# Memory cross-attention: a third key batch staged ahead in an attention buffer, with chunk numbering shortened to match

A Trainium2 kernel in raw Bass, reviewed for correctness before it was run.

## The reference

~~~python
import jax, jax.numpy as jnp
from jax import lax
import numpy as np
D_MODEL = 1024
BATCH = 1
SEQ = 256
DEPTH = 2
DEC_BATCH = 8
DEC_SEQ = 8
PAST_LEN = 2048
PAGE_SIZE = 128
N_MIXERS = 2
N_LAYERS_A = (DEPTH + 1) // 2
N_LAYERS_B = DEPTH // 2
A_HEADS = 8
A_KEY = 128
A_VAL = D_MODEL // A_HEADS
B_HEADS = 4
B_KEY = D_MODEL // 2 // B_HEADS
B_VAL = D_MODEL // B_HEADS
B_GATE_RANK = 16
B_GATE_NORMALIZER = 16.0
CHUNK = 16
MEM_LEN = 256
X_HEADS = 4
X_HEAD_DIM = D_MODEL // X_HEADS
N_EXPERTS = 16
N_GROUPS = 4
EXPERTS_PER_GROUP = N_EXPERTS // N_GROUPS
TOP_K = 2
D_EXPERT = 512
DN_ALPHA = (2 * DEPTH) ** 0.25
DN_BETA = (8 * DEPTH) ** -0.25
LN_EPS = 1e-5
RMS_EPS = 1e-6
A_IN = 2 * A_HEADS * A_KEY + A_HEADS * A_VAL + D_MODEL
B_IN = 2 * B_HEADS * B_KEY + B_HEADS * B_VAL + D_MODEL + B_GATE_RANK
kernel_name = "hgrn2_gla_memxattn_grouped_moe_step"
F32 = jnp.float32
def chunked_gated_linear_attention(q, k, v, g, s0):
    B, T, H, K = q.shape
    V = v.shape[-1]
    c = min(CHUNK, T)
    n = -(-T // c)
    pad = n * c - T
    if pad:
        pw = ((0, 0), (0, pad), (0, 0), (0, 0))
        q, k, v, g = (jnp.pad(a, pw) for a in (q, k, v, g))
    qc = q.reshape(B, n, c, H, K).transpose(0, 1, 3, 2, 4)
    kc = k.reshape(B, n, c, H, K).transpose(0, 1, 3, 2, 4)
    gc = g.reshape(B, n, c, H, K).transpose(0, 1, 3, 2, 4)
    vc = v.reshape(B, n, c, H, V).transpose(0, 1, 3, 2, 4)
    b = jnp.cumsum(gc, axis=3)
    b_mid = b[:, :, :, c // 2:c // 2 + 1, :]
    scores = jnp.einsum('bnhik,bnhjk->bnhij', qc * jnp.exp(b - b_mid), kc * jnp.exp(b_mid - b))
    causal = jnp.tril(jnp.ones((c, c), dtype=bool))
    scores = jnp.where(causal, scores, 0.0)
    o_intra = jnp.einsum('bnhij,bnhjv->bnhiv', scores, vc)
    q_inter = qc * jnp.exp(b)
    b_last = b[:, :, :, -1, :]
    k_state = kc * jnp.exp(b_last[:, :, :, None, :] - b)
    def step(S, inp):
        q_i, k_i, v_i, bl = inp
        o = jnp.einsum('bhck,bhkv->bhcv', q_i, S)
        S = jnp.exp(bl)[..., None] * S + jnp.einsum('bhck,bhcv->bhkv', k_i, v_i)
        return S, o
    S, o_inter = lax.scan(step, s0,
                          (jnp.moveaxis(q_inter, 1, 0), jnp.moveaxis(k_state, 1, 0),
                           jnp.moveaxis(vc, 1, 0), jnp.moveaxis(b_last, 1, 0)))
    o = o_intra + jnp.moveaxis(o_inter, 0, 1)
    o = o.transpose(0, 1, 3, 2, 4).reshape(B, n * c, H, V)[:, :T]
    return o, S
def gated_rmsnorm(o, gate, gain):
    o = o * lax.rsqrt(jnp.mean(o * o, axis=-1, keepdims=True) + RMS_EPS)
    return o * gain.astype(F32) * jax.nn.silu(gate.astype(F32))
def hgrn2_mixer(x, s0, w_in, lb, norm_g, w_out):
    B, T, _ = x.shape
    hk = A_HEADS * A_KEY
    proj = x @ w_in
    q, f, i, gate = jnp.split(proj, [hk, 2 * hk, 2 * hk + A_HEADS * A_VAL], axis=-1)
    q = jax.nn.silu(q.astype(F32)).reshape(B, T, A_HEADS, A_KEY) * (A_KEY ** -0.5)
    fg = lb + (1.0 - lb) * jax.nn.sigmoid(f.astype(F32))
    k = (1.0 - fg).reshape(B, T, A_HEADS, A_KEY)
    logf = jnp.log(fg).reshape(B, T, A_HEADS, A_KEY)
    v = i.astype(F32).reshape(B, T, A_HEADS, A_VAL)
    o, s = chunked_gated_linear_attention(q, k, v, logf, s0.astype(F32))
    o = gated_rmsnorm(o, gate.reshape(B, T, A_HEADS, A_VAL), norm_g)
    return o.reshape(B, T, A_HEADS * A_VAL).astype(x.dtype) @ w_out, s.astype(s0.dtype)
def gla_mixer(x, s0, w_in, w_gk2, b_gk2, norm_g, w_out):
    B, T, _ = x.shape
    hk = B_HEADS * B_KEY
    hv = B_HEADS * B_VAL
    proj = x @ w_in
    q, k, v, gate, lr = jnp.split(proj, [hk, 2 * hk, 2 * hk + hv, 2 * hk + hv + D_MODEL], axis=-1)
    gk = jax.nn.log_sigmoid((lr @ w_gk2 + b_gk2).astype(F32)) / B_GATE_NORMALIZER
    q = q.astype(F32).reshape(B, T, B_HEADS, B_KEY) * (B_KEY ** -0.5)
    k = k.astype(F32).reshape(B, T, B_HEADS, B_KEY)
    v = v.astype(F32).reshape(B, T, B_HEADS, B_VAL)
    o, s = chunked_gated_linear_attention(q, k, v, gk.reshape(B, T, B_HEADS, B_KEY), s0.astype(F32))
    o = gated_rmsnorm(o, gate.reshape(B, T, B_HEADS, B_VAL), norm_g)
    return o.reshape(B, T, hv).astype(x.dtype) @ w_out, s.astype(s0.dtype)
def memory_kv(mem, w_kv):
    B, M, _ = mem.shape
    kv = (mem @ w_kv).reshape(B, M, 2, X_HEADS, X_HEAD_DIM)
    return kv[:, :, 0], kv[:, :, 1]
def memory_cross_attention(x, mem_k, mem_v, w_q, w_o):
    B, T, _ = x.shape
    q = (x @ w_q).reshape(B, T, X_HEADS, X_HEAD_DIM)
    s = jnp.einsum('bthd,bmhd->bhtm', q, mem_k).astype(F32) * (X_HEAD_DIM ** -0.5)
    p = jax.nn.softmax(s, axis=-1).astype(x.dtype)
    o = jnp.einsum('bhtm,bmhd->bthd', p, mem_v).reshape(B, T, D_MODEL)
    return o @ w_o
def grouped_moe(x, router_w, router_bias, w_gate, w_up, w_down):
    scores = jax.nn.sigmoid((x @ router_w).astype(F32))
    sel = scores + router_bias.astype(F32)
    grouped = sel.reshape(*sel.shape[:-1], N_GROUPS, EXPERTS_PER_GROUP)
    group_score = lax.top_k(grouped, TOP_K)[0].sum(-1)
    best = jnp.argmax(group_score, axis=-1)
    in_group = (jnp.arange(N_EXPERTS) // EXPERTS_PER_GROUP) == best[..., None]
    _, idx = lax.top_k(jnp.where(in_group, sel, -jnp.inf), TOP_K)
    w = jnp.take_along_axis(scores, idx, axis=-1)
    w = w / jnp.sum(w, axis=-1, keepdims=True)
    combine = jnp.sum(jax.nn.one_hot(idx, N_EXPERTS, dtype=F32) * w[..., None], axis=-2)
    y = jnp.zeros(x.shape, F32)
    for e in range(N_EXPERTS):
        h = jax.nn.silu(x @ w_gate[e]) * (x @ w_up[e])
        y = y + combine[..., e:e + 1] * (h @ w_down[e]).astype(F32)
    return y.astype(x.dtype)
def post_norm(x, h, g, b):
    z = (DN_ALPHA * x + h).astype(F32)
    mu = jnp.mean(z, axis=-1, keepdims=True)
    var = jnp.mean(jnp.square(z - mu), axis=-1, keepdims=True)
    z = (z - mu) * lax.rsqrt(var + LN_EPS)
    return (z * g.astype(F32) + b.astype(F32)).astype(x.dtype)
def setup_inputs(seed: int = 0) -> dict:
    key = jax.random.key(seed)
    ks = iter(jax.random.split(key, 32))
    def nrm(shape, scale):
        return jax.random.normal(next(ks), shape, F32) * scale
    D = D_MODEL
    return {
        "x_prompt": nrm((BATCH, SEQ, D), 1.0),
        "x_sample": nrm((DEC_BATCH, DEC_SEQ, D), 1.0),
        "state_hgrn": nrm((N_LAYERS_A, DEC_BATCH, A_HEADS, A_KEY, A_VAL), 0.5),
        "state_gla": nrm((N_LAYERS_B, DEC_BATCH, B_HEADS, B_KEY, B_VAL), 1.0),
        "cache_mem_k": nrm((DEPTH, DEC_BATCH, MEM_LEN, X_HEADS, X_HEAD_DIM), 1.0),
        "cache_mem_v": nrm((DEPTH, DEC_BATCH, MEM_LEN, X_HEADS, X_HEAD_DIM), 1.0),
        "mem_prompt": nrm((BATCH, MEM_LEN, D), 1.0),
        "hgrn_w_in": nrm((N_LAYERS_A, D, A_IN), D ** -0.5),
        "hgrn_lb_logits": nrm((DEPTH + 1, A_HEADS * A_KEY), 0.1),
        "hgrn_norm_g": 1.0 + nrm((N_LAYERS_A, A_VAL), 0.02),
        "hgrn_w_out": nrm((N_LAYERS_A, A_HEADS * A_VAL, D), DN_BETA * (A_HEADS * A_VAL) ** -0.5),
        "gla_w_in": nrm((N_LAYERS_B, D, B_IN), D ** -0.5),
        "gla_w_gk2": nrm((N_LAYERS_B, B_GATE_RANK, B_HEADS * B_KEY), B_GATE_RANK ** -0.5),
        "gla_b_gk2": nrm((N_LAYERS_B, B_HEADS * B_KEY), 0.02),
        "gla_norm_g": 1.0 + nrm((N_LAYERS_B, B_VAL), 0.02),
        "gla_w_out": nrm((N_LAYERS_B, B_HEADS * B_VAL, D), DN_BETA * (B_HEADS * B_VAL) ** -0.5),
        "xattn_w_q": nrm((DEPTH, D, D), D ** -0.5),
        "xattn_w_kv": nrm((DEPTH, D, 2 * D), D ** -0.5),
        "xattn_w_o": nrm((DEPTH, D, D), DN_BETA * D ** -0.5),
        "router_w": nrm((D, N_EXPERTS), D ** -0.5),
        "router_bias": nrm((N_EXPERTS,), 0.01),
        "moe_w_gate": nrm((DEPTH, N_EXPERTS, D, D_EXPERT), D ** -0.5),
        "moe_w_up": nrm((DEPTH, N_EXPERTS, D, D_EXPERT), D ** -0.5),
        "moe_w_down": nrm((DEPTH, N_EXPERTS, D_EXPERT, D), DN_BETA * D_EXPERT ** -0.5),
        "ln_g": 1.0 + nrm((DEPTH, 3, D), 0.02),
        "ln_b": nrm((DEPTH, 3, D), 0.02),
    }
def reference(x_prompt, x_sample, state_hgrn, state_gla, cache_mem_k, cache_mem_v, mem_prompt,
              hgrn_w_in, hgrn_lb_logits, hgrn_norm_g, hgrn_w_out,
              gla_w_in, gla_w_gk2, gla_b_gk2, gla_norm_g, gla_w_out,
              xattn_w_q, xattn_w_kv, xattn_w_o,
              router_w, router_bias, moe_w_gate, moe_w_up, moe_w_down,
              ln_g, ln_b):
    lb_all = jnp.cumsum(jax.nn.softmax(hgrn_lb_logits.astype(F32), axis=0), axis=0)
    def run_trunk(x, states_a, states_b, mem_ks, mem_vs):
        new_a, new_b = [], []
        for l in range(DEPTH):
            j = l // N_MIXERS
            if l % N_MIXERS == 0:
                h, s = hgrn2_mixer(x, states_a[j], hgrn_w_in[j], lb_all[l], hgrn_norm_g[j], hgrn_w_out[j])
                new_a.append(s)
            else:
                h, s = gla_mixer(x, states_b[j], gla_w_in[j], gla_w_gk2[j], gla_b_gk2[j],
                                 gla_norm_g[j], gla_w_out[j])
                new_b.append(s)
            x = post_norm(x, h, ln_g[l, 0], ln_b[l, 0])
            c = memory_cross_attention(x, mem_ks[l], mem_vs[l], xattn_w_q[l], xattn_w_o[l])
            x = post_norm(x, c, ln_g[l, 1], ln_b[l, 1])
            m = grouped_moe(x, router_w, router_bias, moe_w_gate[l], moe_w_up[l], moe_w_down[l])
            x = post_norm(x, m, ln_g[l, 2], ln_b[l, 2])
        return x, jnp.stack(new_a), jnp.stack(new_b)
    pkv = [memory_kv(mem_prompt, xattn_w_kv[l]) for l in range(DEPTH)]
    mem_k_prompt = jnp.stack([kv[0] for kv in pkv])
    mem_v_prompt = jnp.stack([kv[1] for kv in pkv])
    za = jnp.zeros((N_LAYERS_A, BATCH, A_HEADS, A_KEY, A_VAL), x_prompt.dtype)
    zb = jnp.zeros((N_LAYERS_B, BATCH, B_HEADS, B_KEY, B_VAL), x_prompt.dtype)
    y_prompt, state_hgrn_prompt, state_gla_prompt = run_trunk(x_prompt, za, zb, mem_k_prompt, mem_v_prompt)
    y_sample, state_hgrn_sample, state_gla_sample = run_trunk(x_sample, state_hgrn, state_gla,
                                                              cache_mem_k, cache_mem_v)
    return (y_prompt, y_sample, state_hgrn_prompt, state_gla_prompt, mem_k_prompt, mem_v_prompt,
            state_hgrn_sample, state_gla_sample)
_drawn_inputs = setup_inputs
def setup_inputs(seed=0):
    import zlib
    import numpy as np
    out = dict(_drawn_inputs(seed))
    spreads = {}
    factors = {'hgrn_norm_g': 3.232, 'gla_b_gk2': 6.455, 'gla_norm_g': 8.0}
    for name, (base, spread) in spreads.items():
        noise = np.random.default_rng([zlib.crc32(name.encode()), seed]).standard_normal(out[name].shape)
        drawn = base * np.exp(spread * noise) if base else spread * noise
        out[name] = __import__('jax').numpy.asarray(drawn.astype(out[name].dtype))
    for name, factor in factors.items():
        out[name] = (out[name] * factor).astype(out[name].dtype)
    return out
~~~

## The kernel before

This version passed the check below.

Parts that the change does not touch are left out, as marked.

~~~python
from contextlib import ExitStack
import concourse.bass as bass
from concourse import mybir
F32 = mybir.dt.float32
F32R = mybir.dt.float32r
I32 = mybir.dt.int32
U32 = mybir.dt.uint32
ACT = mybir.ActivationFunctionType
ALU = mybir.AluOpType
AX_X = mybir.AxisListType.X
P = 128
D = 1024
KT = D // P
LAYERS = 2
PROMPT = 256
SAMPLES, SAMPLE_T = 8, 8
NT = PROMPT + SAMPLES * SAMPLE_T
TILES = 3
CH = 16
NCH = PROMPT // CH
MEM = 256
XH = 4
EXPERTS, GROUPS, EPG = 16, 4, 4
F = 512
ALPHA = (2 * LAYERS) ** 0.25
LN_EPS, RMS_EPS = 1e-5, 1e-6
GATE_NORM = 16.0
BIG = 1e30
NR, NH = 4, 3
NB = 512
GCH = 24
KV_BLOCKS = (4, 4)
IN_BLOCKS = (8, 6)
BLOCKS0 = KV_BLOCKS[0] + IN_BLOCKS[0] + 6
BLOCKS1 = BLOCKS0 + KV_BLOCKS[1] + IN_BLOCKS[1] + 6
MOE_ORDER = []
for _e in range(EPG):
    MOE_ORDER += [("gate", _e, 0), ("gate", _e, 1), ("up", _e, 0), ("up", _e, 1)]
    if _e:
        MOE_ORDER += [("down", _e - 1, 0), ("down", _e - 1, 1)]
MOE_ORDER += [("down", EPG - 1, 0), ("down", EPG - 1, 1)]
GU_LAST = [MOE_ORDER.index(("up", e, 1)) for e in range(EPG)]
T_AFTER = {GU_LAST[1] - 2: 0, GU_LAST[1] + 4: 1, GU_LAST[2] + 4: 2, GU_LAST[3] + 1: 3}
MR, MH = 8, 4
SIDE = {5: ("own", 0), 15: ("ix", 0), 20: ("t", 0), 21: ("t", 1)}
PICK_AFTER = 13
NORM_AFTER = (8, 10)
TAKE_AFTER = 22
NO_ROW = 1000.0
def mixer_shape(l):
    return (8, 128, 1, 1.0) if l == 0 else (4, 256, 2, 1.0 / GATE_NORM)
def first_block(l):
    return KV_BLOCKS[0] if l == 0 else BLOCKS0 + KV_BLOCKS[1]
def kv_outs(l):
    return 16 * (KV_BLOCKS[0] + l * KV_BLOCKS[1]) // 2
def block_kind(l, n):
    kinds = [("f", 2), ("v", 2), ("q", 2), ("gate", 2)] if l == 0 else [("v", 2), ("k", 1), ("q", 1), ("gate", 2)]
    for kind, count in kinds:
        if n < count:
            return kind, n
        n -= count
BATCHES = 1 + SAMPLES
EARLY = 2
KEYS = BATCHES - EARLY
KV_CHUNKS = KEYS + 2
CHUNKS0 = 2 * BLOCKS0 + KV_CHUNKS
CHUNKS1 = 2 * BLOCKS1 + 2 * KV_CHUNKS
def chunk_no(db):
    k = 2 * db
    for l in range(LAYERS):
        if db >= first_block(l) + IN_BLOCKS[l] + 4:
            k += KV_CHUNKS
    return k
def keys_no(l):
    return chunk_no(first_block(l) + IN_BLOCKS[l] + 3) + 2
def in_end(l):
    return chunk_no(first_block(l) + IN_BLOCKS[l])
def us_done(l, h):
    return 2 * h if l == 0 else 16 + 4 * h
def states_all(l, b):
    return sum(len(range(b, mixer_shape(i)[0], 3)) for i in range(l + 1))
def states_no(l, h):
    return (states_all(0, h % 3) if l else 0) + h // 3 + 1
def split_limit(db):
    l = 0 if db < BLOCKS0 else 1
    if db < first_block(l) + IN_BLOCKS[l]:
        return in_end(l) + 1
    ends = sorted([keys_no(0), CHUNKS0, keys_no(1), CHUNKS1])
    return next(end for end in ends if chunk_no(max(db, 0)) < end)
def slot_of(k):
    return (k - CHUNKS0) % NR if k < CHUNKS0 else (k - CHUNKS1) % NR
def hi_slot(k):
    return k % NH if k < CHUNKS0 else (k - CHUNKS0) % NH
def dense_loads(r, last):
    return sum(1 for k in range(last) if slot_of(k) == r)
def loads_of(k):
    return dense_loads(slot_of(k), k + 1)
def moe_loads_of(l, j):
    r = j % MR
    return (dense_loads(r, CHUNKS0 if l == 0 else CHUNKS1) if r < NR else 0) + j // MR + 1
X_ROWS = ((0, 1), (2, 3, 4), (5, 6, 7), ())
SIDES = 4
KT_SLOTS = 5
def side_start(i):
    return 4 if isinstance(i, int) and i == 0 else i * SIDES + 5
def key_copies(l, n, s):
    return 2 * (BATCHES * l + n) + s // 2 + 1
KEY_BANKS = {2: (0, 1, 2, 3), 3: (0, 1, 2, 3), 4: (4, 5, 2, 3), 5: (0, 1, 6, 7), 6: (4, 5, 6, 7), 7: (0, 1, 6, 7), 8: (4, 5, 6, 7)}
def key_before(n, s):
# ... lines 110 to 112 left out
EARLY_BANKS = (4, 7, 5, 4, 7, 5, 4, 6)
# ... lines 114 to 138 left out
def decoder_step(nc, a):
    with ExitStack() as ctx:
        def sb(name, shape, dt=F32):
            return ctx.enter_context(nc.sbuf_tensor(name, shape, dt))
        def sem(name):
            return ctx.enter_context(nc.semaphore(name))
        with nc.sbuf_tensor("raw", [P, NR, 4, NB], F32) as raw:
            pass
        w_lo = sb("w_lo", [P, NR, 4, NB], F32R)
        with nc.sbuf_tensor("hi_raw", [P, NH, 4, NB], F32) as hi_raw:
            pass
        w_hi = sb("w_hi", [P, NH, 4, NB], F32R)
        x = sb("x", [P, TILES, D])
        xt_hi = sb("xt_hi", [P, KT, TILES * P], F32R)
# ... lines 153 to 193 left out
        x_next = [nc.dram_tensor(f"x_next_{part}", (rows, D), F32, kind="Internal").ap() for part, rows in (("prompt", PROMPT), ("sample", NT - PROMPT))]
        x_rows_out = [nc.dram_tensor(f"x_rows_{l}", (1 + NT, D), F32, kind="Internal").ap() for l in range(LAYERS)]
        mem_rows_kept = [nc.dram_tensor(f"mem_rows_kept_{part}", (P, KT, MEM), F32, kind="Internal").ap() for part in ("hi", "lo")]
        ps = ctx.enter_context(nc.psum_tensor("ps", [P, 8, 512], F32))
        def stage(name, tensors):
            with ExitStack() as s:
                return {k: s.enter_context(nc.sbuf_tensor(f"{name}_{k}", shape, dt)) for k, (shape, dt) in tensors.items()}
# ... lines 201 to 205 left out
        for l in range(LAYERS):
            H, V, VB, _ = mixer_shape(l)
# ... lines 208 to 231 left out
            st_mix.append(m)
        st_att = stage("att", {
            "q": ([P, 8, PROMPT], F32), "qs": ([P, 8, SAMPLES, 32], F32), "kt": ([P, KT_SLOTS, 8, MEM], F32),
            "p": ([P, 4, XH, MEM], F32), "pt": ([P, 2, XH, PROMPT], F32), "pts": ([P, 2, 2, XH, P], F32), "rows": ([P, 2, D], F32),
            "mx": ([P, 4, XH], F32), "sum": ([P, 4, XH], F32), "rs": ([P, 4, XH], F32)})
        st_raw = stage("moe_in", {"raw": ([P, MR - NR, 4, NB], F32)})
        st_moe = stage("moe", {
            "lo": ([P, MR - NR, 4, NB], F32R), "hi": ([P, MH - NH, 4, NB], F32R),
            "xn_hi": ([P, TILES, D], F32R), "xn_lo": ([P, TILES, D], F32R), "xg": ([P, D], F32),
            "rt": ([EXPERTS, TILES * P], F32),
# ... lines 242 to 250 left out
            "mc": ([P, 1], F32), "mc2": ([P, 1], F32)})
        loaded = [sem(f"w_loaded{i}") for i in range(MR)]
        w_high = sem("w_high")
        w_low = sem("w_low")
# ... lines 255 to 260 left out
        mem_in, x_in, x_pad = [sem("mem_in0"), sem("mem_in1")], sem("x_in"), sem("x_pad")
        first_in = [sem(f"first_in{i}") for i in range(3)]
        first_high, first_low = sem("first_high"), sem("first_low")
        kv_out = [sem("kv_out0"), sem("kv_out1")]
# ... lines 265 to 283 left out
        at_v = [sem(f"at_v{i}") for i in range(7)]
        at_tr, at_ka, at_kv = sem("at_tr"), sem("at_ka"), sem("at_kv")
        at_sc, at_max, at_exp, at_p = sem("at_sc"), sem("at_max"), sem("at_exp"), sem("at_p")
        at_vs, at_pt, at_pta, at_ptv, at_pv = sem("at_vs"), sem("at_pt"), sem("at_pta"), sem("at_ptv"), sem("at_pv")
        at_ona, at_onv, at_ot, at_oh, at_ol = sem("at_ona"), sem("at_onv"), sem("at_ot"), sem("at_oh"), sem("at_ol")
        rt_w, rt_c, rt_ps, rt_e, rt_g, rt_pos, rt_n, rt_comb = sem("rt_w"), sem("rt_c"), sem("rt_ps"), sem("rt_e"), sem("rt_g"), sem("rt_pos"), sem("rt_n"), sem("rt_comb")
        mo = [{k: sem(f"mo{l}_{k}") for k in (
            "xh", "xl", "side", "read", "p", "xgh", "sil", "h", "t", "hth", "htl", "xa", "z", "zs", "out", "xg_in")}
            for l in range(LAYERS)]
        block = ctx.enter_context(nc.Block())
        def raw_at(r):
            return raw[:, r] if r < NR else st_raw["raw"][:, r - NR]
        def lo_at(r):
            return w_lo[:, r] if r < NR else st_moe["lo"][:, r - NR]
        def value_at(n):
            if n == 1:
                return st_att["rows"][:].rearrange("p r (a m) -> p (r a) m", a=2)
            if n in (0, 2, 6):
                return hi_raw[:, {0: 1, 2: 2, 6: 0}[n]]
            return st_att["kt"][:, (4, 0, 1, 2)[n - 5]].rearrange("p c m -> p (c m)").rearrange("p (a m) -> p a m", a=4)
        def hi_at(r):
            return w_hi[:, r] if r < NH else st_moe["hi"][:, r - NH]
        late_mem = [st_moe[part][:, 0:2, :].rearrange("p t (k m) -> p (t k) m", m=MEM) for part in ("xn_hi", "xn_lo")]
        def mem_parts(db):
            return (st_kv["mem_hi"], st_kv["mem_lo"]) if db < KV_BLOCKS[0] else late_mem
        def kv_staged(db):
            if db < KV_BLOCKS[0]:
                return st_kv["out"][:, db % 2]
            return st_raw["raw"][:, 0, 2 * (db % 2):2 * (db % 2) + 2, :]
        def early_keys(n):
            return st_att["p"][:, 2 * n:2 * n + 2].rearrange("p t h m -> p (t h m)")
        def high_low_values(l):
            return w_hi[:, hi_slot(in_end(l) + 1)].rearrange("p (f a) n -> p f (a n)", f=2)
        def high_low_keys(l):
            return w_hi[:, hi_slot(in_end(l) + 2), 2, 0:PROMPT].rearrange("p (f k) -> p f k", f=2)
        def masked_keys(l):
            return w_hi[:, hi_slot(in_end(l) + 2), 0:2, :].rearrange("p f (j k) -> p f j k", j=4)
        def chunk_of(w, col, half):
            return w[half * 512:(half + 1) * 512, col:col + NB].rearrange("(k p) n -> p k n", p=P)
        def up_rows(w, half):
            return w[half * 512:(half + 1) * 512, :].rearrange("(p k) n -> p k n", k=4)
        def down_rows(w, half):
            return w[half * 256:(half + 1) * 256, :].rearrange("(p k) (u n) -> p (k u) n", k=2, u=2)
        def block_source(db):
            if db < KV_BLOCKS[0]:
                return a["xattn_w_kv"][db // 4], (db % 4) * NB
            l = 0 if db < BLOCKS0 else 1
            if db < first_block(l):
                return a["xattn_w_kv"][1], (4 + db - first_block(1)) * NB
            n = db - first_block(l)
            if n < IN_BLOCKS[l]:
                kind, c = block_kind(l, n)
                if l == 0:
                    return a["hgrn_w_in"][0], {"q": 0, "f": 1024, "v": 2048, "gate": 3072}[kind] + c * NB
                return a["gla_w_in"][0], {"q": 0, "k": 512, "v": 1024, "gate": 2048}[kind] + c * NB
            n -= IN_BLOCKS[l]
            w = (a["hgrn_w_out" if l == 0 else "gla_w_out"][0], a["xattn_w_q"][l], a["xattn_w_o"][l])[n // 2]
            return w, (n % 2) * NB
        @block.sync
        def _(sp):
            def load(k, groups, src, dst=None):
                l = 0 if k < CHUNKS0 else 1
                n = k - NR - keys_no(l)
                if k >= CHUNKS0 and k - CHUNKS0 < NR:
                    sp.wait_ge(w_used, at(CHUNKS0 - 7 + slot_of(k), groups, GCH))
                elif 0 <= n < KEYS:
                    sp.wait_ge(at_tr, 4 * (BATCHES * l + EARLY + n + 1))
                elif k >= NR:
                    sp.wait_ge(w_used, at(k - NR + 1, groups, GCH))
                sp.dma_start(raw[:, slot_of(k)] if dst is None else dst, src).then_inc(loaded[slot_of(k)], 16)
            def memory(l, kind, n):
                if n == 0:
                    for par in range(2):
                        sp.wait_ge(kv_out[par], kv_outs(l))
                src = a["mem_k_prompt" if kind == "k" else "mem_v_prompt"][l, 0] if n == 0 else a["cache_mem_" + kind][l, n - 1]
                return src.rearrange("(p t) (u h) d -> p t u (h d)", p=P, u=2)
            def values(l, n):
                sp.dma_start(value_at(n).rearrange("p (t u) c -> p t u c", u=2), memory(l, "v", n)).then_inc(at_v[n if n < NH else n - 2], 16)
            def dense(first, last, groups):
                for k in range(first, last):
                    l = 0 if k < CHUNKS0 else 1
                    n = k - keys_no(l)
                    if 0 <= n < KV_CHUNKS:
                        kind, n = ("k", n + EARLY) if n < KEYS else ("v", n - KEYS + NH)
                        load(k, groups, memory(l, kind, n), raw[:, slot_of(k)].rearrange("p (t u) c -> p t u c", u=2))
                        if (kind, n) == ("k", 3 + EARLY):
                            values(l, 0)
                        elif (kind, n) == ("k", BATCHES - 1):
                            values(l, 2)
                            values(l, 6)
                        elif (kind, n) == ("v", 4):
                            sp.wait_ge(at_sc, 4 * l + 3)
                            values(l, 5)
                            sp.wait_ge(at_sc, 4 * l + 4)
                            for n in range(7, BATCHES):
                                values(l, n)
                    else:
                        k2 = k - l * KV_CHUNKS - (KV_CHUNKS if n >= KV_CHUNKS else 0)
                        w, col = block_source(k2 // 2)
                        load(k, groups, chunk_of(w, col, k2 % 2))
            def group(l, base, groups, g, first):
                order = [4, 5, 6, 7, 0, 1, 2, 3] + list(range(MR, GCH)) if first else range(GCH)
                for j in order:
                    what, e, half = MOE_ORDER[j]
                    w = a["moe_w_" + what][l]
                    expert = g * EPG + e
                    if isinstance(g, int):
                        w = w[expert]
                    else:
                        w = w[bass.ds(expert, 1)].rearrange("a r c -> (a r) c")
                    src = down_rows(w, half) if what == "down" else up_rows(w, half)
                    if first and NR <= j < MR:
                        sp.wait_ge(at_ol, 4 * (l + 1))
                    elif first and j < NR:
                        sp.wait_ge(w_used, at(base - NR + j + 1, groups, GCH))
                    else:
                        sp.wait_ge(w_used, at(base + j - MR + 1, groups, GCH))
                    sp.dma_start(raw_at(j % MR), src).then_inc(loaded[j % MR], 16)
            for t in range(2):
                sp.dma_start(st_kv["mem"][:, t, :], a["mem_prompt"][0, t * P:(t + 1) * P, :]).then_inc(mem_in[t], 16)
            w, col = block_source(0)
            for kc in range(4):
                sp.dma_start(raw[:, slot_of(0), kc, :], w[kc * P:(kc + 1) * P, col:col + NB]).then_inc(first_in[kc] if kc < 3 else loaded[slot_of(0)], 16)
            for k in range(1, 3):
                w, col = block_source(k // 2)
# ... lines 409 to 417 left out
            for l in range(LAYERS):
                H, V, VB, _ = mixer_shape(l)
# ... lines 420 to 434 left out
                if l == 1:
                    dense(done, done + 2 * KV_BLOCKS[1], groups)
                    sp.wait_ge(mo[0]["out"], groups * 32)
                    for t in range(TILES):
                        sp.dma_start(x[0:live(t), t, :], x_next[t // 2][(t % 2) * P:(t % 2) * P + live(t), :]).then_inc(x_in, 16)
                    done += 2 * KV_BLOCKS[1]
                dense(done, in_end(l), groups)
                sp.wait_ge(mx_scan, 8 * l + H)
                state_in(0)
                state_in(1)
                dense(in_end(l), in_end(l) + NR, groups)
                state_in(2)
                done = in_end(l) + NR
                for h in range(H):
                    n = 8 * l + h
                    sp.wait_ge(hd_end, n + 1)
                    sp.dma_start(s_fin[h], m["st"][:, n % 2, V:2 * V]).then_inc(s_out[n % 2], 16)
                    sp.wait_ge(hd_ss, us_done(l, h + 1))
                    sp.dma_start(s_new[:, h].rearrange("b k v -> k b v"), m["states"][h % 3]).then_inc(s0_out[h % 3], 16)
                    if h + 3 < H:
                        state_in(h + 3)
                last = CHUNKS0 if l == 0 else CHUNKS1
                dense(done, done + 1, groups)
                sp.wait_ge(at_z, l + 1)
                values(l, 1)
                for n in range(EARLY):
                    sp.dma_start(early_keys(n).rearrange("p (t u c) -> p t u c", t=2, u=2), memory(l, "k", n)).then_inc(first_in[n], 16)
                dense(done + 1, last, groups)
                done = last
                group(l, last, 0 if groups is None else groups, 0, True)
                sp.wait_ge(rt_n, l + 1)
                nl = sp.value_load(n_last[0:1, 0:1], min_val=3, max_val=11)
                with sp.Fori(1, nl) as i:
                    group(l, last, i if groups is None else groups + i, i % GROUPS, False)
                group(l, last, nl if groups is None else groups + nl, GROUPS - 1, False)
                groups = nl + 1 if groups is None else groups + nl + 1
            sp.wait_ge(mo[1]["out"], nl * 32 + 32)
            nc.sync.sem_inc(y_out, 1)
            for par in range(2):
                sp.wait_ge(s_out[par], 16 * 6)
            for b in range(3):
                sp.wait_ge(s0_out[b], 16 * states_all(1, b))
        @block.gpsimd
        def _(pool):
            steps = [0]
            def link(ins):
                steps[0] += 1
                ins.then_inc(pool_step, 1)
                pool.wait_ge(pool_step, steps[0])
            def select(t, fill, base, pattern, mult, op=ALU.is_ge):
                link(nc.gpsimd.affine_select(out=t, in_=t, compare_op=op, fill=fill, base=base,
                                             pattern=pattern, channel_multiplier=mult))
            link(nc.gpsimd.memset(ident[:], 0.0))
            select(ident[:], 1.0, 0, [[-1, P]], 1, ALU.not_equal)
            nc.gpsimd.sem_inc(ident_made, 1)
# ... lines 490 to 535 left out
            for c in range(4):
                rows = slice(32 * c, 32 * c + 32)
                link(nc.gpsimd.tensor_copy(mask4[rows, :], mask_f[rows, 4 * c:4 * c + 4]))
                link(nc.gpsimd.tensor_copy(own_rows[rows, 8 * c:8 * c + 8], ident[rows, 40 * c:40 * c + 8]))
            nc.gpsimd.sem_inc(consts, 1)
            def kv_store(db):
# ... lines 542 to 637 left out
            for l in range(LAYERS):
                H, V, VB, _ = mixer_shape(l)
# ... lines 640 to 662 left out
                for b in range(3):
                    pool.wait_ge(s0_out[b], 16 * states_all(l, b))
                nc.gpsimd.memset(st_att["qs"][:], 0.0).then_inc(at_z, 1)
                split_query(chunk_no(first_block(l) + IN_BLOCKS[l] + 2), groups)
                load_ln(3 * l + 1)
# ... lines 668 to 710 left out
        def _(act):
            splits = [0]
            def split(k, groups):
                r = slot_of(k)
                act.wait_ge(loaded[r], at(16 * loads_of(k), groups, 16 * GCH // MR))
                for l in range(LAYERS):
                    if k in (in_end(l) + 1, in_end(l) + 2):
# ... lines 718 to 720 left out
                elif 0 <= k - keys_no(0 if k < CHUNKS0 else 1) - KV_CHUNKS < NH:
                    act.wait_ge(w_used, at(keys_no(0 if k < CHUNKS0 else 1) + KV_CHUNKS, groups, GCH))
                elif k >= NH:
                    act.wait_ge(w_used, at(k - NH + 1, groups, GCH))
                nc.scalar.activation(hi_at(hi_slot(k)), raw_at(r), ACT.Copy).then_inc(w_high, 1)
            def split_expert(l, j, g, first):
                base = CHUNKS0 if l == 0 else CHUNKS1
                act.wait_ge(loaded[j % MR], at(16 * moe_loads_of(l, j), g, 16 * GCH // MR))
                act.wait_ge(w_used, at(base if first and j < MH else base + j - MH + 1, g, GCH))
                nc.scalar.activation(hi_at(j % MH), raw_at(j % MR), ACT.Copy).then_inc(w_high, 1)
            def split_next(n, g):
                k = CHUNKS0 + n
                act.wait_ge(loaded[slot_of(k)], at(16 * loads_of(k) + 16 * GCH // MR, g, 16 * GCH // MR))
                act.wait_ge(w_used, at(CHUNKS0 + GCH - MH + n + 1, g, GCH))
                nc.scalar.activation(hi_at(hi_slot(k)), raw_at(slot_of(k)), ACT.Copy).then_inc(w_high, 1)
# ... lines 736 to 760 left out
            def layer_norm(q, u, moe=False):
# ... lines 762 to 764 left out
                def keys_early(pieces):
                    for i in pieces:
                        n, s = i // 4, i % 4
                        act.wait_ge(at_tr, 4 * BATCHES * (q // 3) + i + 1)
                        nc.scalar.activation(st_att["kt"][:, n, 2 * s:2 * s + 2, :], ps[:, EARLY_BANKS[i], :].rearrange("p (b m) -> p b m", b=2),
                                             ACT.Copy).then_inc(at_kv if s % 2 else at_ka, 1)
# ... lines 771 to 847 left out
            def first_piece(kc):
                act.wait_ge(first_in[kc] if kc < 3 else loaded[slot_of(0)], 16)
                nc.scalar.activation(hi_at(hi_slot(0))[:, kc, :], raw_at(slot_of(0))[:, kc, :], ACT.Copy).then_inc(first_high if kc < 3 else w_high, 1)
            memory_rows(0, 0)
# ... lines 852 to 871 left out
            for l in range(LAYERS):
# ... lines 873 to 935 left out
                else:
                    k = in_end(1) + 1
                    r = slot_of(k)
                    act.wait_ge(loaded[r], at(16 * loads_of(k), groups, 16 * GCH // MR))
                    act.wait_ge(hd_us, us_done(l, H))
                    act.wait_ge(w_used, at(k - NH + 1, groups, GCH))
                    nc.scalar.activation(hi_at(hi_slot(k))[:, 0:2], raw_at(r)[:, 0:2], ACT.Copy).then_inc(first_high, 1)
                    nc.scalar.activation(hi_at(hi_slot(k))[:, 2:4], raw_at(r)[:, 2:4], ACT.Copy).then_inc(w_high, 1)
# ... lines 944 to 956 left out
                def keys_out(n):
                    for s in (0, 2):
                        act.wait_ge(at_tr, 4 * (BATCHES * l + n) + s + 1)
                        if n >= KT_SLOTS:
                            act.wait_ge(at_sc, 4 * l + (2 if n == KT_SLOTS else 3))
# ... lines 962 to 978 left out
                def rows_out(r):
                    if r == 0:
                        act.wait_ge(w_used, at(keys_no(l) + KV_CHUNKS, groups, GCH))
                    else:
                        act.wait_ge(at_vs, l + 1)
                    nc.scalar.activation(t_["rows"][:, r, 0:NB], ps[:, 6 - 2 * r, :], ACT.Copy).then_inc(at_ona, 1)
                def rows_back(r):
                    act.wait_ge(at_ot, 2 * l + r + 1)
# ... lines 987 to 1108 left out
        def _(dve):
# ... lines 1110 to 1117 left out
            def split_expert(k, j, g):
                dve.wait_ge(w_high, at(k + 1, g, GCH))
                nc.vector.tensor_tensor(lo_at(j % MR), raw_at(j % MR), hi_at(j % MH).bitcast(F32), ALU.subtract).then_inc(w_low, 1)
            def split_half(k, half, g):
                dve.wait_ge(w_high, at(k + 1, g, GCH))
# ... lines 1123 to 1249 left out
            for l in range(LAYERS):
# ... lines 1251 to 1391 left out
                def head_out(h):
# ... lines 1393 to 1398 left out
                    nc.vector.tensor_tensor(xt_lo[:, rows, 0:NT], m["y"][:], xt_hi[:, rows, 0:NT].bitcast(F32), ALU.subtract)
                    nc.vector.tensor_tensor(xt_hi[:, rows, NT:TILES * P], m["y"][:, :, PROMPT:NT], xt_hi[:, rows, PROMPT:NT].bitcast(F32), ALU.subtract).then_inc(hd_fin, 1)
                def head_states(h, turns_of):
                    n = 8 * l + h
# ... lines 1403 to 1448 left out
                def keys_out(n):
                    for s in (1, 3):
                        dve.wait_ge(at_tr, 4 * (BATCHES * l + n) + s + 1)
                        if n >= KT_SLOTS:
                            dve.wait_ge(at_sc, 4 * l + (2 if n == KT_SLOTS else 3))
# ... lines 1454 to 1472 left out
                def rows_out(r):
                    if r == 0:
                        dve.wait_ge(w_used, at(keys_no(l) + KV_CHUNKS, groups, GCH))
                    else:
                        dve.wait_ge(at_vs, l + 1)
                    nc.vector.tensor_copy(t_["rows"][:, r, NB:D], ps[:, 7 - 2 * r, :]).then_inc(at_onv, 1)
                def rows_back(r):
                    dve.wait_ge(at_oh, 4 * l + 2 + r + 1)
# ... lines 1481 to 1528 left out
                V_ = nc.vector
# ... lines 1530 to 1696 left out
        def _(pe):
# ... lines 1698 to 1828 left out
            def keys_turned(l, pieces):
                for i in pieces:
                    n, s = i // 4, i % 4
                    rows = early_keys(n).rearrange("p (t c) -> p t c", t=2)
                    if s == 0:
                        pe.wait_ge(first_in[n], 16 * (l + 2))
                    if i in (3, 5):
                        pe.wait_ge(at_ka, 2 * BATCHES * l + i // 2)
                    elif i in (4, 6):
                        pe.wait_ge(at_kv, 2 * BATCHES * l + i // 2 - 1)
                    for b2 in range(2):
                        for mh in range(2):
                            ins = nc.tensor.transpose(ps[:, EARLY_BANKS[i], b2 * MEM + mh * P:b2 * MEM + (mh + 1) * P],
                                                      rows[:, mh, (2 * s + b2) * P:(2 * s + b2 + 1) * P], ident[:])
                    ins.then_inc(at_tr, 1)
            def route_two(u):
                pe.wait_ge(rt_w, 2)
# ... lines 1846 to 1858 left out
            def block_norm(db, groups, q, u):
# ... lines 1860 to 1867 left out
                if q % 3 == 0:
                    keys_turned(q // 3, range(2, 7))
                    pe.wait_ge(evac[db % 2], db // 2 + 1)
                    keys_turned(q // 3, range(7, 8))
                    pe.wait_ge(at_ka, 2 * BATCHES * (q // 3) + 3)
                    pe.wait_ge(at_kv, 2 * BATCHES * (q // 3) + 3)
                elif q % 3 == 1:
                    keep_busy(4, 7)
# ... lines 1876 to 1939 left out
            def head_output(l, h):
                H, V, VB, _ = mixer_shape(l)
# ... lines 1942 to 1981 left out
            def head_mean(l, h):
                H, V, VB, _ = mixer_shape(l)
# ... lines 1984 to 2012 left out
            for l in range(LAYERS):
                H, V, VB, _ = mixer_shape(l)
# ... lines 2015 to 2055 left out
                        head_scores(l, h + 1)
                    else:
                        half_tile(last, groups, 0, 0, (8 * l, VB))
                    if h and h + 1 < H:
                        head_keys(l, h + 1)
                    head_inter(l, h)
                    if h:
                        head_mean(l, h - 1)
                    head_output(l, h)
                    if h == 0:
                        head_keys(l, 1)
                        keep_busy(9 if l == 0 else 5, 4)
                    head_samples(l, h, (0, 1))
                half_tile(last, groups, 0, 1, (8 * l, VB))
                if l == 1:
                    head_samples(l, H - 1, (2, 3))
                half_tile(last, groups, 0, 2, (8 * l, VB))
                head_mean(l, H - 1)
                db = last
                second_half(db, groups, (8 * l, VB))
                block_norm(db + 1, groups, 3 * l, 2 + 3 * l)
                query_high_first(db + 2, groups, 2 + 3 * l)
                dense(db + 2, groups, "T", halves=(1,))
                dense(db + 3, groups, "T")
                pe.wait_ge(evac[db % 2], db // 2 + 2)
                t_ = st_att
                def keys_in(n):
                    k = keys_no(l) + n - EARLY
                    pe.wait_ge(loaded[slot_of(k)], at(16 * loads_of(k), groups, 16 * GCH // MR))
                    rows = raw[:, slot_of(k)].rearrange("p (t u) c -> p t (u c)", u=2)
                    for s in range(4):
                        if n == KT_SLOTS and s >= 2:
                            pe.wait_ge(at_exp, 4 * l + 2)
                        elif n == 4 and s < 2:
                            pe.wait_ge(at_exp, 4 * l + 1)
                        elif n > 2:
                            pe.wait_ge(at_ka if s % 2 == 0 else at_kv, key_copies(l, key_before(n, s), s))
                        for b2 in range(2):
                            for mh in range(2):
                                ins = nc.tensor.transpose(ps[:, key_bank(n, s), b2 * MEM + mh * P:b2 * MEM + (mh + 1) * P],
                                                          rows[:, mh, (2 * s + b2) * P:(2 * s + b2 + 1) * P], ident[:])
                        ins.then_inc(at_tr, 1)
                def prompt_scores():
                    pe.wait_ge(evac[(db + 3) % 2], (db + 3) // 2 + 1)
                    pe.wait_ge(at_ka, key_copies(l, 0, 3))
                    pe.wait_ge(at_kv, key_copies(l, 0, 3))
                    for t in range(2):
                        for hh in range(XH):
                            for kc in range(2):
                                ins = mm(ps[:, 4 + 2 * t + hh // 2, (hh % 2) * MEM:(hh % 2 + 1) * MEM], t_["q"][:, 2 * hh + kc, t * P:(t + 1) * P],
                                         t_["kt"][:, 0, 2 * hh + kc, :], start=kc == 0, stop=kc == 1)
                        ins.then_inc(at_sc, 1)
                def sample_scores(r):
                    pe.wait_ge(at_ka, key_copies(l, 4 * r + 4, 3))
                    pe.wait_ge(at_kv, key_copies(l, 4 * r + 4, 3))
                    if r:
                        pe.wait_ge(at_exp, 4 * l + 1)
# ... lines 2113 to 2122 left out
                sample_scores(0)
                for n in range(6, BATCHES):
                    keys_in(n)
                sample_scores(1)
# ... lines 2127 to 2131 left out
                def sample_values(r):
                    pe.wait_ge(at_pta, 4 * l + 2 + r + 1)
                    pe.wait_ge(at_ptv, 4 * l + 2 + r + 1)
                    rows = []
                    for n in range(4 * r + 1, 4 * r + 5):
                        k = keys_no(l) + KEYS + n - NH
                        if n < NH or n >= 5:
                            pe.wait_ge(at_v[n if n < NH else n - 2], 16 * (l + 1))
                            rows.append(value_at(n).rearrange("p (t u) c -> p t (u c)", u=2))
                        else:
                            pe.wait_ge(loaded[slot_of(k)], at(16 * loads_of(k), groups, 16 * GCH // MR))
                            rows.append(raw[:, slot_of(k)].rearrange("p (t u) c -> p t (u c)", u=2))
                    for hh in range(XH):
                        for mh in range(2):
                            for b in range(4):
                                ins = mm(ps[32 * b:32 * b + 32, 6 - 2 * r + hh // 2, (hh % 2) * MEM:(hh % 2 + 1) * MEM], t_["pts"][:, r, mh, hh, 32 * b:32 * b + 32],
                                         rows[b][:, mh, hh * MEM:(hh + 1) * MEM], start=mh == 0, stop=mh == 1)
                    if r == 0:
                        ins.then_inc(w_used, KV_CHUNKS)
                    else:
                        ins.then_inc(at_vs, 1)
                def samples_rows(r):
# ... lines 2154 to 2157 left out
                    for b8 in range(8):
                        ins = nc.tensor.transpose(ps[:, 2 + 4 * r + b8 // 4, (b8 % 4) * P:(b8 % 4 + 1) * P], t_["rows"][:, r, b8 * P:(b8 + 1) * P], ident[:])
                    ins.then_inc(at_ot, 1)
                pe.wait_ge(at_ka, key_copies(l, BATCHES - 1, 3))
                pe.wait_ge(at_kv, key_copies(l, BATCHES - 1, 3))
                for t in range(2):
                    pe.wait_ge(at_p, 4 * l + t + 1)
# ... lines 2165 to 2169 left out
                pe.wait_ge(at_v[0], 16 * (l + 1))
                rows = value_at(0).rearrange("p (t u) c -> p t (u c)", u=2)
                for c in range(2):
                    for b4 in range(4):
                        for mh in range(2):
                            ins = mm(ps[:, 2 - 2 * c + b4 // 2, (b4 % 2) * PROMPT:(b4 % 2 + 1) * PROMPT], rows[:, mh, (4 * c + b4) * P:(4 * c + b4 + 1) * P],
                                     t_["pt"][:, mh, (4 * c + b4) // 2, :], start=mh == 0, stop=mh == 1)
                    ins.then_inc(at_pv, 1)
# ... lines 2178 to 2332 left out
_INS = ["x_prompt", "x_sample", "state_hgrn", "state_gla", "cache_mem_k", "cache_mem_v", "mem_prompt",
# ... lines 2334 to 2336 left out
_OUTS = [("y_prompt", (1, PROMPT, D)), ("y_sample", (SAMPLES, SAMPLE_T, D)),
# ... lines 2338 to 2340 left out
def kernel(**inputs):
# ... lines 2342 to 2346 left out
    for name in _INS:
        arrays[f"in_{name}"] = _np.ascontiguousarray(inputs[name])
        aps[name] = nc.dram_tensor(f"in_{name}", arrays[f"in_{name}"].shape, F32, kind="ExternalInput").ap()
    for name, shape in _OUTS:
        aps[name] = nc.dram_tensor(f"out_{name}", shape, F32, kind="ExternalOutput").ap()
# ... lines 2352 to 2355 left out
~~~

## The change

The change takes one more batch of memory keys out of the streamed weight ring. Batch 2 is loaded early into `st_att["pt"]`, which is idle until the softmax probabilities are transposed, just as batches 0 and 1 are staged in `st_att["p"]`. The ring then carries six key chunks and two value chunks per layer instead of seven and two, so key transposes can start sooner. Chunk numbers, slots and waits follow from the new constant `AHEAD`.

~~~diff
--- before.py
+++ after.py
@@ -60,9 +60,10 @@
             return kind, n
         n -= count
 BATCHES = 1 + SAMPLES
 EARLY = 2
-KEYS = BATCHES - EARLY
+AHEAD = EARLY + 1
+KEYS = BATCHES - AHEAD
 KV_CHUNKS = KEYS + 2
 CHUNKS0 = 2 * BLOCKS0 + KV_CHUNKS
 CHUNKS1 = 2 * BLOCKS1 + 2 * KV_CHUNKS
 def chunk_no(db):
@@ -311,8 +312,10 @@
                 return st_kv["out"][:, db % 2]
             return st_raw["raw"][:, 0, 2 * (db % 2):2 * (db % 2) + 2, :]
         def early_keys(n):
             return st_att["p"][:, 2 * n:2 * n + 2].rearrange("p t h m -> p (t h m)")
+        def key_ahead():
+            return st_att["pt"][:].rearrange("p r h q -> p (r h q)")
         def high_low_values(l):
             return w_hi[:, hi_slot(in_end(l) + 1)].rearrange("p (f a) n -> p f (a n)", f=2)
         def high_low_keys(l):
             return w_hi[:, hi_slot(in_end(l) + 2), 2, 0:PROMPT].rearrange("p (f k) -> p f k", f=2)
@@ -346,9 +349,9 @@
                 n = k - NR - keys_no(l)
                 if k >= CHUNKS0 and k - CHUNKS0 < NR:
                     sp.wait_ge(w_used, at(CHUNKS0 - 7 + slot_of(k), groups, GCH))
                 elif 0 <= n < KEYS:
-                    sp.wait_ge(at_tr, 4 * (BATCHES * l + EARLY + n + 1))
+                    sp.wait_ge(at_tr, 4 * (BATCHES * l + AHEAD + n + 1))
                 elif k >= NR:
                     sp.wait_ge(w_used, at(k - NR + 1, groups, GCH))
                 sp.dma_start(raw[:, slot_of(k)] if dst is None else dst, src).then_inc(loaded[slot_of(k)], 16)
             def memory(l, kind, n):
@@ -363,11 +366,11 @@
                 for k in range(first, last):
                     l = 0 if k < CHUNKS0 else 1
                     n = k - keys_no(l)
                     if 0 <= n < KV_CHUNKS:
-                        kind, n = ("k", n + EARLY) if n < KEYS else ("v", n - KEYS + NH)
+                        kind, n = ("k", n + AHEAD) if n < KEYS else ("v", n - KEYS + NH)
                         load(k, groups, memory(l, kind, n), raw[:, slot_of(k)].rearrange("p (t u) c -> p t u c", u=2))
-                        if (kind, n) == ("k", 3 + EARLY):
+                        if (kind, n) == ("k", 3 + AHEAD):
                             values(l, 0)
                         elif (kind, n) == ("k", BATCHES - 1):
                             values(l, 2)
                             values(l, 6)
@@ -458,8 +461,9 @@
                 sp.wait_ge(at_z, l + 1)
                 values(l, 1)
                 for n in range(EARLY):
                     sp.dma_start(early_keys(n).rearrange("p (t u c) -> p t u c", t=2, u=2), memory(l, "k", n)).then_inc(first_in[n], 16)
+                sp.dma_start(key_ahead().rearrange("p (t u c) -> p t u c", t=2, u=2), memory(l, "k", EARLY)).then_inc(first_in[EARLY], 16)
                 dense(done + 1, last, groups)
                 done = last
                 group(l, last, 0 if groups is None else groups, 0, True)
                 sp.wait_ge(rt_n, l + 1)
@@ -2079,11 +2083,15 @@
                 dense(db + 3, groups, "T")
                 pe.wait_ge(evac[db % 2], db // 2 + 2)
                 t_ = st_att
                 def keys_in(n):
-                    k = keys_no(l) + n - EARLY
-                    pe.wait_ge(loaded[slot_of(k)], at(16 * loads_of(k), groups, 16 * GCH // MR))
-                    rows = raw[:, slot_of(k)].rearrange("p (t u) c -> p t (u c)", u=2)
+                    if n == EARLY:
+                        pe.wait_ge(first_in[n], 16 * (l + 2))
+                        rows = key_ahead().rearrange("p (t c) -> p t c", t=2)
+                    else:
+                        k = keys_no(l) + n - AHEAD
+                        pe.wait_ge(loaded[slot_of(k)], at(16 * loads_of(k), groups, 16 * GCH // MR))
+                        rows = raw[:, slot_of(k)].rearrange("p (t u) c -> p t (u c)", u=2)
                     for s in range(4):
                         if n == KT_SLOTS and s >= 2:
                             pe.wait_ge(at_exp, 4 * l + 2)
                         elif n == 4 and s < 2:
~~~

## The check

The check is the build for the chip, then a run in the instruction-level simulator with its race detector on. The run must end, and the outputs must be finite and agree with the reference within bounds. The ways it can end:

A. it passes
B. a data race: two accesses to the same memory (SBUF, PSUM or DRAM) that nothing orders, a PSUM bank conflict among them
C. a semaphore race: a wait that different increments can meet, or an increment or clear that is not ordered with a wait and can change what the wait sees
D. deadlock or hang: instructions wait on each other for ever, whether the build finds the cycle, the simulator stops, or the run times out
E. NaN or inf turns up in an output or on the way
F. wrong values: finite, but they differ from the reference by more than the check allows
G. a read of memory that was never written or still holds another tile's data, or an access out of bounds
H. the build refuses the kernel: no space, an operand or instruction that the hardware rules do not allow, or a check of the builder such as low-precision accumulation
I. the chip stops the program with an error

## The review, before the run

**New numbers.** `KEYS` goes from 7 to 6, `KV_CHUNKS` from 9 to 8, `CHUNKS0` from 45 to 44 and `CHUNKS1` from 86 to 84. Layer 0 streams keys in chunks 32..37, values 3 and 4 in 38 and 39, and output weights in 40..43. Layer 1 uses 72..77, 78..79 and 80..83.

**Shape and dtype of the new buffer: safe.** `pt` holds 2·4·256 = 2048 fp32 per partition. It splits into t=2, u=2, c=512, matching `memory`. The transposes read fp32, as they did from `raw`.

**`first_in[2]`: safe.** It gets 16 at startup, 32 in layer 0 and 48 in layer 1. `pe.wait_ge(first_in[n], 16 * (l + 2))` asks for 32 and 48.

**Reuse of `pt` by the softmax: safe.** The probability copies follow later PE transposes, so key batch 2 has been read by then.

**`pt` at load time: open.** The DMA starts after `at_z`, like `p` and `rows`, which are declared around `pt`. The overlaid mixer layout is not shown, so some risk remains.

**Raw ring: safe.**
- A load that replaces a key waits for `4 * (BATCHES * l + AHEAD + n + 1)`. For k=36 that is 16, so batch 3 in chunk 32 has been turned.
- k=38 and k=39 wait for batches 5 and 6.
- k=42 and k=43 wait for `w_used` 39 and 40, and `ins.then_inc(w_used, KV_CHUNKS)` reaches 40.
- `slot_of` still gives slot j to chunk CHUNKS0-4+j, which the first expert group needs. The `CHUNKS0 - 7 + slot_of(k)` wait still matches the last expert user of each slot.

**Deadlock: none found.** All six streamed keys are issued before SP waits on `at_sc`. `values(l, 0)` still follows chunk 35 (75 in layer 1), whose load has waited for the last query chunk, so the high slots are free.

**High-part slots: least trusted.** `value_at` parks three value batches in the memory of `w_hi` with a literal table: `hi_raw[:, {0: 1, 2: 2, 6: 0}[n]]`. `hi_slot` depends on chunk numbers, which moved, but the table did not.

First three output-weight chunks and their high slots:
- Before, layer 0: 41, 42, 43 in slots 2, 0, 1.
- Before, layer 1: relative 37, 38, 39 in slots 1, 2, 0.
- After, layer 0: 40, 41, 42 in slots 1, 2, 0.
- After, layer 1: relative 36, 37, 38 in slots 0, 1, 2.

Besides the `loaded` wait, the ACT split of these chunks waits only for `w_used` at `keys_no + KV_CHUNKS`. `sample_values(0)` raises that. It covers value 2, and value 0 through the earlier prompt product on PE.

It does not cover value 6. Batch 6 is read in `sample_values(1)`, which signals `at_vs`. That call also needs values 7 and 8, which SP issues late, after `at_sc` reaches `4 * l + 4`.

Before the change, the first output chunk never used slot 0 in either layer. Slot 0 was the only slot with that property, which suggests the odd table was chosen for it. After the change, layer 1's chunk 80 goes to slot 0. If ACT splits it between `rows_out(0)` and `rows_out(1)`, it overwrites value 6 while PE may still read it. Neither the `loaded` wait nor the `w_used` wait orders that read. The race detector should report it in layer 1.

The ACT call order is hidden. If every output split follows `rows_out(1)`, its `at_vs` wait closes the hole. The same holds if `sample_values(1)` runs before `sample_values(0)`. The `at_pta` counts and the `at_ot` order suggest r=0 runs first.

**Numerics:** the arithmetic is unchanged, and no read of unwritten memory was found.

Chances: A 0.25, B 0.61, C 0.02, D 0.04, E 0.01, F 0.04, G 0.01, H 0.01, I 0.01.

Forecast: B

## The result

The version failed with a data race.

~~~text
RaceCondition: Single-core race (core 0)
WRITE(w_hi) without proper synchronization with prior op READ(hi_raw) which is PE instruction #5140, but this WRITE is only synchronized with PE instructions through #5138.
Prior Instruction I-11812 :  PE Matmult out=[dt.float32@ps_set+133120:[[4096, 32], [1, 256]]] in=[dt.float32@hi_raw_set:[[6144, 128], [1, 256]], dt.float32@att_pts_set+1056:[[2048, 128], [1, 32]]] start_tensor_calc=True stop_tensor_calc=False tile_size=(128, 32) tile_position=(0, 32) 
Current Instruction I-3080 : ACT Activation wait:S[w_used]>=R[Activation_tmp_3072] out=[dt.float32r@w_hi_set:[[6144, 128], [1, 2048]]] in=[dt.float32@raw_set:[[8192, 128], [1, 2048]], 0, 1, 0] func=ActivationFunctionType.Copy  update:S[w_high]++1
~~~

## The repair

A later version passed the same check. Against the failing version:

~~~diff
--- before.py
+++ after.py
@@ -294,19 +294,19 @@
         block = ctx.enter_context(nc.Block())
         def raw_at(r):
             return raw[:, r] if r < NR else st_raw["raw"][:, r - NR]
         def lo_at(r):
             return w_lo[:, r] if r < NR else st_moe["lo"][:, r - NR]
         def value_at(n):
             if n == 1:
                 return st_att["rows"][:].rearrange("p r (a m) -> p (r a) m", a=2)
             if n in (0, 2, 6):
-                return hi_raw[:, {0: 1, 2: 2, 6: 0}[n]]
+                return hi_raw[:, {0: 0, 2: 1, 6: 2}[n]]
             return st_att["kt"][:, (4, 0, 1, 2)[n - 5]].rearrange("p c m -> p (c m)").rearrange("p (a m) -> p a m", a=4)
         def hi_at(r):
             return w_hi[:, r] if r < NH else st_moe["hi"][:, r - NH]
         late_mem = [st_moe[part][:, 0:2, :].rearrange("p t (k m) -> p (t k) m", m=MEM) for part in ("xn_hi", "xn_lo")]
         def mem_parts(db):
             return (st_kv["mem_hi"], st_kv["mem_lo"]) if db < KV_BLOCKS[0] else late_mem
         def kv_staged(db):
             if db < KV_BLOCKS[0]:
                 return st_kv["out"][:, db % 2]
~~~

## Why

**The fault.** The literal table in `value_at` depends on the chunk numbering, and the change moved that numbering without moving the table. `return hi_raw[:, {0: 1, 2: 2, 6: 0}[n]]` parks value batches 0, 2 and 6 in the memory of `w_hi`. `hi_slot(k)` says which of those three slots each output-weight chunk overwrites. With `KEYS = BATCHES - AHEAD`, `KV_CHUNKS` falls from 9 to 8 and `CHUNKS0` from 45 to 44.

In layer 1 `keys_no(1)` is now 72, so the first output-weight chunk is 72 + 8 = 80. Its high slot is (80 − 44) % 3 = 0. Before the change that chunk was 82, and (82 − 45) % 3 = 1.

**The order that was missing.** The ACT split of chunk 80 takes the branch `elif 0 <= k - keys_no(0 if k < CHUNKS0 else 1) - KV_CHUNKS < NH:`. It waits for `w_used` at `keys_no + KV_CHUNKS`. On PE that count is reached when the last matmul of `sample_values(0)` adds 8, in `ins.then_inc(w_used, KV_CHUNKS)`. Value 6 is read only in `sample_values(1)`, which signals `at_vs`. Nothing the split waits on covers that read.

**The message, decoded.**
- The write goes to `w_hi_set` at offset 0, slot 0, and reads `raw_set` at offset 0, raw slot 0. Chunk 80 fits both, since `slot_of(80)` is (80 − 84) % 4 = 0. Chunk 42, layer 0's user of high slot 0, would read raw slot 2.
- The read operand `att_pts_set+1056` is 1024 + 32. In `pts` that means r=1, mh=0, hh=0, b=1, so n = 4·1 + 1 + 1 = 6.
- The output offset 133120 is 32·4096 + 4·512. That is partition 32 and bank 4, which matches `6 - 2 * r + hh // 2` for r=1.
- The b=1 matmul is the second of `sample_values(1)`. If it is #5140, then b=0 is #5139. #5138 fits the last matmul of `sample_values(0)`, the one that raises `w_used`.

Layer 0 does not show the fault. Its first output chunk is 40, in high slot 1, which holds value 0. Value 6's slot there is taken by chunk 42, the third.

**The repair.** The one changed line is `return hi_raw[:, {0: 0, 2: 1, 6: 2}[n]]`. The chunk renumbering moved every output chunk's high slot by −1 modulo 3 in both layers, and the table now moves by the same amount.

| Value | Split over its slot, layer 0 | Split over its slot, layer 1 |
|---|---|---|
| 0 | third | first |
| 2 | first | second |
| 6 | second | third |

These are exactly the relations of the passing version before the change. The first split in either layer now lands on value 0 or value 2. Both have been read by the time `w_used` arrives.

This cures the overwrite rather than hiding it, because the early split no longer touches memory that is still to be read. No wait was added. No wait printed in `split` protects value 6 from the later splits; that rests on where they stand in ACT's order, which is not printed. The table is still a literal that the next renumbering can break.

**Not settled.** The printed code does not show how ACT's second and third output splits are ordered after `sample_values(1)`. That the two which land on value 6, layer 0's second and layer 1's third, are so ordered rests on the two passing runs. An alternative would be to make the chunk 80 split also wait for `at_vs` (not run). It could delay that split.

## On a chip

Yes, it can do harm: ACT could write the high part of the output weights over value batch 6 while PE still has to read it, giving wrong attention rows for one sample, depending on timing and with no ordering to prevent it. This rests on the code and on the Trainium skill's architecture overview, which says that the engines run in parallel and that unsynchronised access to the same memory is a real hazard; no chip run is shown.

## The review in hindsight

The review was right in letter and in cause. The deciding step was "`hi_slot` depends on chunk numbers, which moved, but the table did not." It then listed the slots of the first output chunks before and after, in both layers. That showed slot 0 coming first in layer 1, where neither layer had it first before.

It also asked which signal covers which reader. `w_used` comes from `sample_values(0)`, while value 6 is read in `sample_values(1)` under `at_vs`. The tool's message names the same pair of instructions, the same slot and the same wait.

Its condition on the ACT call order was the remaining doubt, and it was stated as such. The suspicion it left open about `pt` at load time did not show up: the repaired version keeps that buffer and passes. No real flaw is visible.

## What to carry to other kernels

When a change renumbers a ring, look for every fixed slot table that shares memory with that ring, and recompute which new user lands on each entry in every layer or trip. For each overlap, check that the writer's wait is raised after the last reader of that very entry, not merely after an earlier reader of a neighbouring one. A literal index that was correct under the old count is best derived from the slot function, or rechecked whenever a constant in that function changes.
